# Start-up of the hybrid layer kernel: finer x loading and sum of squares, split parameter loads, tensor-engine warm-up, later trailing attention steps

A Trainium2 kernel in raw Bass, reviewed for correctness before it was run.

## The reference

~~~python
import math
import jax, jax.numpy as jnp
from jax import lax
import numpy as np
D_MODEL = 2048
BATCH = 1
SEQ = 256
DEPTH = 1
CHUNK = 64
Q_BLOCK = 128
FOX_HEADS = 8
FOX_HEAD_DIM = 128
DIFF_HEADS = 8
DIFF_QK_DIM = 64
DIFF_HEAD_DIM = 2 * DIFF_QK_DIM
ROPE_DIM = DIFF_QK_DIM // 4
ROPE_THETA = 500000.0
D_FF = 5504
CONV_WIDTH = 3
EPS = 1e-6
NEG_INF = -1e30
FOX_W = FOX_HEADS * FOX_HEAD_DIM
DIFF_W = DIFF_HEADS * DIFF_HEAD_DIM
MIX_W = FOX_W + DIFF_W
IN_COLS = 3 * FOX_W + FOX_HEADS + 3 * DIFF_W
kernel_name = "hybrid_fox_diffattn_convffn"
def rms_norm(x, g):
    xf = x.astype(jnp.float32)
    y = xf * lax.rsqrt(jnp.mean(xf * xf, axis=-1, keepdims=True) + EPS)
    return (y * g.astype(jnp.float32)).astype(x.dtype)
def partial_rope(x, cos, sin):
    half = ROPE_DIM // 2
    xr, xp = x[..., :ROPE_DIM], x[..., ROPE_DIM:]
    x1, x2 = xr[..., :half], xr[..., half:]
    c = cos[None, :, None, None, :].astype(x.dtype)
    s = sin[None, :, None, None, :].astype(x.dtype)
    rot = jnp.concatenate([x1 * c - x2 * s, x2 * c + x1 * s], axis=-1)
    return jnp.concatenate([rot, xp], axis=-1)
def mixer_layer(x, norm1_g, w_in, b_forget, fox_q_g, fox_k_g, diff_q_g, diff_k_g,
                lam_q1, lam_k1, lam_q2, lam_k2, diff_subln_g, w_out, layer_idx):
    B, S, _ = x.shape
    nb = S // Q_BLOCK
    lambda_init = 0.8 - 0.6 * math.exp(-0.3 * layer_idx)
    h = rms_norm(x, norm1_g)
    proj = h @ w_in
    cuts = [FOX_W, 2 * FOX_W, 3 * FOX_W, 3 * FOX_W + FOX_HEADS,
            3 * FOX_W + FOX_HEADS + DIFF_W, 3 * FOX_W + FOX_HEADS + 2 * DIFF_W]
    fq, fk, fv, flog, dq, dk, dv = jnp.split(proj, cuts, axis=-1)
    pos = jnp.arange(S, dtype=jnp.int32)
    fq = rms_norm(fq.reshape(B, S, FOX_HEADS, FOX_HEAD_DIM), fox_q_g)
    fk = rms_norm(fk.reshape(B, S, FOX_HEADS, FOX_HEAD_DIM), fox_k_g)
    fv = fv.reshape(B, S, FOX_HEADS, FOX_HEAD_DIM)
    log_f = jax.nn.log_sigmoid(flog.astype(jnp.float32) + b_forget.astype(jnp.float32))
    c = jnp.cumsum(log_f, axis=1)
    fq_blk = fq.reshape(B, nb, Q_BLOCK, FOX_HEADS, FOX_HEAD_DIM).transpose(1, 0, 3, 2, 4)
    cq_blk = c.reshape(B, nb, Q_BLOCK, FOX_HEADS).transpose(1, 0, 3, 2)
    fk_h = fk.transpose(0, 2, 1, 3)
    fv_h = fv.transpose(0, 2, 1, 3)
    ck = c.transpose(0, 2, 1)
    inv_freq = ROPE_THETA ** (-jnp.arange(0, ROPE_DIM, 2, dtype=jnp.float32) / ROPE_DIM)
    ang = pos.astype(jnp.float32)[:, None] * inv_freq[None, :]
    cos, sin = jnp.cos(ang), jnp.sin(ang)
    dq = partial_rope(rms_norm(dq.reshape(B, S, DIFF_HEADS, 2, DIFF_QK_DIM), diff_q_g), cos, sin)
    dk = partial_rope(rms_norm(dk.reshape(B, S, DIFF_HEADS, 2, DIFF_QK_DIM), diff_k_g), cos, sin)
    dv_h = dv.reshape(B, S, DIFF_HEADS, DIFF_HEAD_DIM).transpose(0, 2, 1, 3)
    dq_blk = dq.reshape(B, nb, Q_BLOCK, DIFF_HEADS, 2, DIFF_QK_DIM).transpose(1, 0, 3, 4, 2, 5)
    dk_h = dk.transpose(0, 2, 3, 1, 4)
    lam = (jnp.exp(jnp.sum(lam_q1.astype(jnp.float32) * lam_k1.astype(jnp.float32)))
           - jnp.exp(jnp.sum(lam_q2.astype(jnp.float32) * lam_k2.astype(jnp.float32)))
           + lambda_init)
    qpos_blk = pos.reshape(nb, Q_BLOCK)
    fox_scale = FOX_HEAD_DIM ** -0.5
    diff_scale = DIFF_QK_DIM ** -0.5
    def attend_block(args):
        fq_b, cq_b, dq_b, qpos = args
        s_f = jnp.einsum('bhqd,bhkd->bhqk', fq_b, fk_h).astype(jnp.float32) * fox_scale
        s_f = s_f + cq_b[..., :, None] - ck[..., None, :]
        frame_mask = pos[None, :] <= qpos[:, None]
        p_f = jax.nn.softmax(jnp.where(frame_mask, s_f, NEG_INF), axis=-1)
        o_f = jnp.einsum('bhqk,bhkd->bhqd', p_f.astype(fv_h.dtype), fv_h)
        s_d = jnp.einsum('bhcqd,bhckd->bhcqk', dq_b, dk_h).astype(jnp.float32) * diff_scale
        chunk_mask = (pos[None, :] // CHUNK) <= (qpos[:, None] // CHUNK)
        p_d = jax.nn.softmax(jnp.where(chunk_mask, s_d, NEG_INF), axis=-1)
        a_d = p_d[:, :, 0] - lam * p_d[:, :, 1]
        o_d = jnp.einsum('bhqk,bhkd->bhqd', a_d.astype(dv_h.dtype), dv_h)
        o_d = rms_norm(o_d, diff_subln_g) * (1.0 - lambda_init)
        return o_f, o_d
    o_f, o_d = lax.map(attend_block, (fq_blk, cq_blk, dq_blk, qpos_blk))
    o_f = o_f.transpose(1, 0, 3, 2, 4).reshape(B, S, FOX_W)
    o_d = o_d.transpose(1, 0, 3, 2, 4).reshape(B, S, DIFF_W)
    mixed = jnp.concatenate([o_f, o_d], axis=-1)
    return x + mixed @ w_out
def conv_ffn(x, norm2_g, w_up, conv_w, conv_b, w_down):
    h = rms_norm(x, norm2_g)
    u = h @ w_up
    u = lax.conv_general_dilated(
        u, conv_w[:, None, :].astype(u.dtype), window_strides=(1,),
        padding=[(CONV_WIDTH - 1, 0)], dimension_numbers=('NWC', 'WIO', 'NWC'),
        feature_group_count=2 * D_FF) + conv_b
    gate, val = jnp.split(u, 2, axis=-1)
    return x + (jax.nn.silu(gate) * val) @ w_down
def setup_inputs(seed: int = 0) -> dict:
    key = jax.random.key(seed)
    ks = jax.random.split(key, 20)
    f32 = jnp.float32
    nrm = lambda k, shape, s: jax.random.normal(k, shape, f32) * s
    gain = lambda k, shape: 1.0 + 0.02 * jax.random.normal(k, shape, f32)
    return {
        "x": jax.random.normal(ks[0], (BATCH, SEQ, D_MODEL), f32),
        "norm1_g": gain(ks[1], (DEPTH, D_MODEL)),
        "w_in": nrm(ks[2], (DEPTH, D_MODEL, IN_COLS), D_MODEL ** -0.5),
        "b_forget": 3.0 + 0.5 * jax.random.normal(ks[3], (DEPTH, FOX_HEADS), f32),
        "fox_q_g": gain(ks[4], (DEPTH, FOX_HEAD_DIM)),
        "fox_k_g": gain(ks[5], (DEPTH, FOX_HEAD_DIM)),
        "diff_q_g": gain(ks[6], (DEPTH, DIFF_QK_DIM)),
        "diff_k_g": gain(ks[7], (DEPTH, DIFF_QK_DIM)),
        "lam_q1": nrm(ks[8], (DEPTH, DIFF_QK_DIM), 0.1),
        "lam_k1": nrm(ks[9], (DEPTH, DIFF_QK_DIM), 0.1),
        "lam_q2": nrm(ks[10], (DEPTH, DIFF_QK_DIM), 0.1),
        "lam_k2": nrm(ks[11], (DEPTH, DIFF_QK_DIM), 0.1),
        "diff_subln_g": gain(ks[12], (DEPTH, DIFF_HEAD_DIM)),
        "w_out": nrm(ks[13], (DEPTH, MIX_W, D_MODEL), MIX_W ** -0.5),
        "norm2_g": gain(ks[14], (DEPTH, D_MODEL)),
        "w_up": nrm(ks[15], (DEPTH, D_MODEL, 2 * D_FF), D_MODEL ** -0.5),
        "conv_w": nrm(ks[16], (DEPTH, CONV_WIDTH, 2 * D_FF), CONV_WIDTH ** -0.5),
        "conv_b": nrm(ks[17], (DEPTH, 2 * D_FF), 0.02),
        "w_down": nrm(ks[18], (DEPTH, D_FF, D_MODEL), D_FF ** -0.5),
    }
def reference(x, norm1_g, w_in, b_forget, fox_q_g, fox_k_g, diff_q_g, diff_k_g,
              lam_q1, lam_k1, lam_q2, lam_k2, diff_subln_g, w_out, norm2_g,
              w_up, conv_w, conv_b, w_down):
    for l in range(DEPTH):
        x = mixer_layer(x, norm1_g[l], w_in[l], b_forget[l], fox_q_g[l], fox_k_g[l],
                        diff_q_g[l], diff_k_g[l], lam_q1[l], lam_k1[l], lam_q2[l],
                        lam_k2[l], diff_subln_g[l], w_out[l], l)
        x = conv_ffn(x, norm2_g[l], w_up[l], conv_w[l], conv_b[l], w_down[l])
    return x
_drawn_inputs = setup_inputs
def setup_inputs(seed=0):
    import zlib
    import numpy as np
    out = dict(_drawn_inputs(seed))
    spreads = {}
    factors = {'norm1_g': 2.754,
     'fox_q_g': 8.0,
     'fox_k_g': 8.0,
     'diff_q_g': 4.749,
     'diff_k_g': 5.14,
     'lam_k1': 8.0,
     'lam_q2': 8.0,
     'diff_subln_g': 5.8,
     'norm2_g': 4.179,
     'conv_b': 4.385}
    for name, (base, spread) in spreads.items():
        noise = np.random.default_rng([zlib.crc32(name.encode()), seed]).standard_normal(out[name].shape)
        drawn = base * np.exp(spread * noise) if base else spread * noise
        out[name] = __import__('jax').numpy.asarray(drawn.astype(out[name].dtype))
    for name, factor in factors.items():
        out[name] = (out[name] * factor).astype(out[name].dtype)
    return out
~~~

## The kernel before

This version passed the check below.

Parts that the change does not touch are left out, as marked.

~~~python
from contextlib import ExitStack
import numpy as np
import concourse.bass as bass
from concourse import mybir
F32 = mybir.dt.float32
F32R = mybir.dt.float32r
ALU = mybir.AluOpType
ACT = mybir.ActivationFunctionType
AX_X = mybir.AxisListType.X
P = 128
S, D, F = 256, 2048, 5504
H = 8
HD = 128
HEADS = 2 * H
M = S // P
KT = D // P
FT = F // P
QKV = 3 * HD
CHUNK, ROPE_HALF, DQK = 64, 8, 64
EPS = 1e-6
NEG = -1e30
LAMBDA_INIT = 0.2
RING = 4
PW = 1024
W0 = 2 * (QKV + H)
W1 = 2 * QKV
IN_PIECES = 8 * HEADS
OUT_PIECES, UP_PIECES, DOWN_PIECES = KT * KT // 8, 2 * FT * KT // 8, FT * KT // 8
OUT0 = IN_PIECES
UP0 = OUT0 + OUT_PIECES
DOWN0 = UP0 + UP_PIECES
ALL_PIECES = DOWN0 + DOWN_PIECES
OCTET = 8
SROW = P + S
C_ID, C_TRI, C_FM, C_DM, C_COS, C_SIN, C_END = np.cumsum([0, P, 2 * P, SROW, SROW, 64, 64]).tolist()
R_FG, R_DG, R_BF, R_LAM, R_END = np.cumsum([0, 2 * HD, 2 * HD, M * H, 4 * DQK]).tolist()
V_G1, V_G2, V_SG, V_CW, V_END = np.cumsum([0, KT, KT, 1, 8 * FT]).tolist()
B_T, B_S, B_O = 4, 5, 7
FORGET_BANKS = (1, 7, 0)
FOX_AT = dict(turn=2, scores=3, probs=5, values=6)
DIFF_AT = dict(turn=3, scores=4)
TRAIL_AT = dict(probs=0, values=1, norm=2)
FORGET_AT = dict(sums=3, rows=4)
OUT_AT = dict(turn=1, scores=2, probs=4, values=5)
def hybrid_layer_kernel(nc, xT_d, w0_d, win_d, wrest_d, const_d, sel_d, row_d, vec_d, out_d):
    with ExitStack() as ctx:
        def sb(name, cols, dt=F32, parts=P, stack=ctx):
            return stack.enter_context(nc.sbuf_tensor(name, [parts, cols], dt))
        def sem(name):
            return ctx.enter_context(nc.semaphore(name))
        ps = ctx.enter_context(nc.psum_tensor("ps", [P, 8 * 512], F32))
        raw = sb("raw", RING * PW)
        w_hi = sb("w_hi", RING * PW, F32R)
        w_lo = sb("w_lo", RING * PW, F32R)
        xT = sb("xT", KT * S)
        xs = sb("xs", KT * 2 * S, F32R)
        vec = sb("vec", V_END)
        r2bc = sb("r2bc", S)
        sqt = sb("sqt", 2 * S)
        accx = sb("accx", PW)
        ones_mean = sb("ones_mean", P)
        lo_t = sb("lo_t", 2 * S)
        s_t = sb("s_t", 2 * S)
        u_t = sb("u_t", 2 * (S + 2))
        y2_t = sb("y2_t", 2 * S)
        y1_t = sb("y1_t", 2 * S)
        silu_t = sb("silu_t", S)
        a_t = sb("a_t", S)
        xu = sb("xu", 2 * S)
        ms2 = y2_t[:, S:2 * S]
        with ExitStack() as att:
            def sa(name, cols, dt=F32, parts=P):
                return sb(name, cols, dt, parts, att)
            mixed = sa("mixed", KT * 2 * S, F32R)
            bias = sa("bias", H * SROW)
            hbias = sa("hbias", SROW)
            const = sa("const", C_END)
            sel = sa("sel", H * P, F32, H)
            row = sa("row", R_END)
            ones_sub = sa("ones_sub", P)
            ones_one = sa("ones_one", P)
            qkv = sa("qkv", 2 * M * QKV)
            xsq = qkv[:, 0:PW]
            sq = sa("sq", M * 2 * HD)
            qn = sa("qn", M * 2 * HD)
            ss, ss2, rs, rsg, nt8 = [sa(n, 8) for n in ("ss", "ss2", "rs", "rsg", "nt8")]
            rms_in, r1g, nt1 = [sa(n, M) for n in ("rms_in", "r1g", "nt1")]
            oms = sa("oms", S)
            org = sa("org", S)
            rope = sa("rope", 4 * 64)
            qkT = sa("qkT", 512)
            s_sb = sa("s_sb", 2 * SROW)
            mx = sa("mx", 4)
            nmx = sa("nmx", 4)
            lsum = sa("lsum", 4)
            rl = sa("rl", 4)
            rll = sa("rll", 2)
            pd = sa("pd", SROW)
            pT = sa("pT", SROW)
            osq = sa("osq", S)
            ors = sa("ors", S)
            on = sa("on", S)
            r1 = sa("r1", M)
            lamt = sa("lamt", 2 * DQK)
            lams = sa("lams", 4)
            z = sa("z", 6 * M * H)
            cT = sa("cT", S, F32, H)
            cq = sa("cq", M * H)
            sg = sa("sg", 1)
        a_s = sb("a_s", FT * 2 * S, F32R)
        x_landed = [sem(f"x_landed{c}") for c in range(4)]
        raw_landed = [sem(f"raw_landed{s}") for s in range(RING)]
        vec_landed, const_landed = sem("vec_landed"), sem("const_landed")
        row_landed, sel_landed = sem("row_landed"), sem("sel_landed")
        ones_set, pad_set = sem("ones_set"), sem("pad_set")
        r1_in, r1_ln, r1_guess, r1_sq, r1_half = [sem("r1_" + n) for n in ("in", "ln", "guess", "sq", "half")]
        rstd_in, rstd_ln, rstd_guess, rstd_sq = [sem("rstd_" + n) for n in ("in", "ln", "guess", "sq")]
        ors_in, ors_ln, ors_guess, ors_sq, ors_half = [sem("ors_" + n) for n in ("in", "ln", "guess", "sq", "half")]
        r2_in, r2_ln, r2_guess, r2_sq, r2_half = [sem("r2_" + n) for n in ("in", "ln", "guess", "sq", "half")]
        xhi_ready, xs_ready = sem("xhi_ready"), sem("xs_ready")
        xsq_step, xsum_ready, rms1_mm, r1_ready = sem("xsq_step"), sem("xsum_ready"), sem("rms1_mm"), sem("r1_ready")
        hi_ready, split_done, piece_used = sem("hi_ready"), sem("split_done"), sem("piece_used")
        evac_done, z_evac = sem("evac_done"), sem("z_evac")
        sumsq_done, rstd_half, rstd_done, normed = sem("sumsq_done"), sem("rstd_half"), sem("rstd_done"), sem("normed")
        rope_prod, rope_done = sem("rope_prod"), sem("rope_done")
        tp_done, qkT_ready, s_done = sem("tp_done"), sem("qkT_ready"), sem("s_done")
        rowmax_done, negmax_done, exp_done = sem("rowmax_done"), sem("negmax_done"), sem("exp_done")
        recip_done, lrecip_done, map2_done, p_ready = sem("recip_done"), sem("lrecip_done"), sem("map2_done"), sem("p_ready")
# ... lines 129 to 138 left out
        v_lo, v_sum, v_u, v_y2, v_y1, v_y = [sem(f"v_{n}") for n in ("lo", "sum", "u", "y2", "y1", "y")]
        a_done, a_hi, a_lo = sem("a_done"), sem("a_hi"), sem("a_lo")
        ou_done, o_done, stored = sem("ou_done"), sem("o_done"), sem("stored")
        def bank(b, lo=0, n=512):
            return ps[:, b * 512 + lo:b * 512 + lo + n]
        def f32(ap):
            return ap.bitcast(F32)
        def slot(t, s, n=PW, at=0):
            return t[:, s * PW + at:s * PW + at + n]
        def tile(t, i, n=S, width=S, at=0):
            return t[:, bass.ds(i * width + at, n)]
        ident = const[:, C_ID:C_ID + P]
        block = ctx.enter_context(nc.Block())
        @block.sync
        def _(sp):
            for c in range(4):
                w = KT * S // 4
                sp.dma_start(xT[:, c * w:(c + 1) * w], xT_d[:, c * w:(c + 1) * w]).then_inc(x_landed[c], 16)
                sp.dma_start(slot(raw, c, W0), w0_d[c]).then_inc(raw_landed[c], 16)
            for b in range(RING, 8):
                sp.wait_ge(split_done, b - RING + 1)
                sp.dma_start(slot(raw, b % RING, W0), w0_d[b]).then_inc(raw_landed[b % RING], 16)
            with sp.Fori(2, IN_PIECES // RING) as i:
                for b in range(RING):
                    sp.wait_ge(split_done, i * RING + (b - RING + 1))
                    sp.dma_start(slot(raw, b, W1), win_d[bass.ds(i * (RING * P) + (b - 8) * P, P), :]
                                 ).then_inc(raw_landed[b], 16)
            with sp.Fori(IN_PIECES // RING, ALL_PIECES // RING) as i:
                for b in range(RING):
                    sp.wait_ge(split_done, i * RING + (b - RING + 1))
                    sp.dma_start(slot(raw, b), wrest_d[bass.ds(i * (RING * P) + (b - IN_PIECES) * P, P), :]
                                 ).then_inc(raw_landed[b], 16)
            for g in range(ALL_PIECES // RING * RING, ALL_PIECES):
                sp.wait_ge(split_done, g - RING + 1)
                sp.dma_start(slot(raw, g % RING), wrest_d[(g - IN_PIECES) * P:(g - IN_PIECES + 1) * P, :]
                             ).then_inc(raw_landed[g % RING], 16)
            for n in range(KT):
                sp.wait_ge(o_done, n + 1)
                sp.dma_start(out_d[n * P:(n + 1) * P, :], tile(xT, n)).then_inc(stored, 16)
            sp.wait_ge(stored, 16 * KT)
        @block.tensor
        def _(pe):
            def mm3_tokens(p, W, kt, s, k2):
                wh, wl = slot(w_hi, s, W, k2 * W), slot(w_lo, s, W, k2 * W)
                for m in range(M):
                    o = bank(2 * p + m, 0, W)
                    xh = xs[:, kt * 2 * S + m * P:kt * 2 * S + (m + 1) * P]
                    xl = xs[:, kt * 2 * S + S + m * P:kt * 2 * S + S + (m + 1) * P]
                    pe.matmul(o, xh, wh, start=(kt == 0), stop=False, skip_group_check=True)
                    pe.matmul(o, xh, wl, start=False, stop=False, skip_group_check=True)
                    last = pe.matmul(o, xl, wh, start=False, stop=(kt == KT - 1), skip_group_check=True)
# ... lines 190 to 209 left out
            def prob_transposes(f, kind):
# ... lines 211 to 214 left out
                last.then_inc(pt_done, 1)
            def values(f, p, first=False):
                pe.wait_ge(pT_ready, f)
                if not first:
# ... lines 219 to 221 left out
                pe.matmul(bank(B_O, P, P), v[1], pT[:, S:SROW], start=False, stop=True,
                          skip_group_check=True).then_inc(pv_done, 1)
            def subln_sums(f):
                pe.wait_ge(osq_done, f)
                pe.matmul(bank(B_O, S, S), ones_sub[:], osq[:], start=True, stop=True,
                          skip_group_check=True).then_inc(ors_mm, 1)
            def forget_sums():
                pe.wait_ge(nlf_ready, 1)
# ... lines 230 to 237 left out
                pe.matmul(bank(0, S + H, H), ones_one[:], nlf[0], start=False, stop=True,
                          skip_group_check=True).then_inc(c_mm, 1)
            def forget_rows(h):
                if h == 0:
                    pe.wait_ge(sel_landed, 16)
                    pe.wait_ge(c_copied, 1)
                if h >= 3:
                    pe.wait_ge(bias_built, h - 2)
                pe.matmul(bank(FORGET_BANKS[h % 3], 0, S), sel[:, h * P:(h + 1) * P], cT[:], start=True, stop=True,
                          skip_group_check=True).then_inc(cbc_mm, 1)
            def attention_steps(f, p, kind, b, at, first=False):
                if b == at["turn"]:
# ... lines 250 to 261 left out
            def trailing_steps(f, p, b, first=False):
                if b == TRAIL_AT["probs"]:
                    prob_transposes(f - 1, "diff")
                if b == TRAIL_AT["values"]:
                    values(f - 1, p, first)
                if b == TRAIL_AT["norm"]:
                    subln_sums(f - 1)
            def frame(f, par, kind, trail=False, first=False, second=False):
                W = QKV + H if kind is None else QKV
                for b in range(8):
                    pe.wait_ge(split_done, f * 8 + (b + 1))
                    if b == 0 and kind is not None and not first:
                        pe.wait_ge(evac_done, f * 4 - 4)
                    if b == 0 and second:
                        pe.wait_ge(bias_built, H)
                    for k2 in range(2):
                        kt = 2 * b + k2
                        if kind is None:
                            pe.wait_ge(xs_ready, kt + 1)
                        last = mm3_tokens(par, W, kt, b % RING, k2)
                    last.then_inc(piece_used, 1)
                    if trail:
                        trailing_steps(f, par, b, first=second)
                    if kind is not None:
                        attention_steps(f, 1 - par, kind, b, FOX_AT if kind == "fox" else DIFF_AT, first)
            frame(0, 0, None)
            pe.wait_ge(xsum_ready, 1)
            pe.wait_ge(ones_set, 1)
            for m in range(M):
                last = pe.matmul(bank(B_O, m, 1), accx[:, m * P:(m + 1) * P], ones_mean[:, 0:1], start=True, stop=True,
                                 skip_group_check=True)
            last.then_inc(rms1_mm, 1)
            pe.wait_ge(const_landed, 16)
            frame(1, 1, "diff", first=True)
            frame(2, 0, "diff", trail=True, second=True)
            frame(3, 1, "diff", trail=True)
            with pe.Fori(2, H // 2) as i:
                frame(i * 2, 0, "diff", trail=True)
                frame(i * 2 + 1, 1, "diff", trail=True)
            frame(H, 0, "diff", trail=True)
            frame(H + 1, 1, "fox", trail=True)
            with pe.Fori(H // 2 + 1, H) as i:
                frame(i * 2, 0, "fox")
                frame(i * 2 + 1, 1, "fox")
            for b in range(8):
                pe.wait_ge(split_done, OUT0 + b + 1)
                for t in range(8):
                    kt, n = 2 * b + t // 4, t % 4
# ... lines 310 to 312 left out
                    if b == 0 and t == 2:
                        pe.wait_ge(evac_done, 4 * HEADS)
                    if kt == KT - 1 and n == 0:
                        pe.wait_ge(mixlo_done, HEADS)
                    mxt = mixed[:, kt * 2 * S:(kt + 1) * 2 * S]
# ... lines 318 to 320 left out
            def out_pair(i, first):
                for b in range(4):
                    pe.wait_ge(split_done, i * 4 + (OUT0 + 8 + b + 1))
                    if b % 2 == 0 and not first:
                        pe.wait_ge(x1_done, i * 2 + (3 + b // 2))
# ... lines 326 to 333 left out
            def up_pair(i, first):
                for b in range(4):
                    pe.wait_ge(split_done, i * 4 + (UP0 + b + 1))
                    if b % 2 == 0 and not first:
                        pe.wait_ge(v_sum if b else g_sum, i)
# ... lines 339 to 345 left out
                    if first and b == 1:
                        pe.wait_ge(x1sum_done, KT)
                        pe.matmul(bank(0, 0, S), ones_mean[:], accx[:, 0:S], start=True, stop=True,
                                  skip_group_check=True).then_inc(rms2_mm, 1)
            up_pair(0, True)
            with pe.Fori(1, FT) as i:
                up_pair(i, False)
            def down_piece(d, kt, s, edge=None):
                pe.wait_ge(split_done, d + (DOWN0 + 1))
                if edge == "start0":
                    pe.wait_ge(a_lo, FT - 2)
# ... lines 357 to 375 left out
            down_piece(42, 42, 2, "stop")
            down_piece(43, 0, 3, "start1")
            with pe.Fori(11, 21) as j:
                for b in range(4):
                    down_piece(j * 4 + b, j * 4 + (b - FT), b)
            down_piece(84, 41, 0)
            down_piece(85, 42, 1, "stop")
        @block.scalar
        def _(act):
            def split_hi(G, s, round_, w=PW, free=True):
                act.wait_ge(raw_landed[s], round_ * 16)
                if free:
                    act.wait_ge(piece_used, G - (RING - 1))
                act.activation(slot(w_hi, s, w), slot(raw, s, w), ACT.Copy).then_inc(hi_ready, 1)
            def x_hi(kt):
                if kt % 4 == 0:
                    act.wait_ge(x_landed[kt // 4], 16)
                act.activation(xs[:, kt * 2 * S:kt * 2 * S + S], xT[:, kt * S:(kt + 1) * S], ACT.Copy,
                               scale=vec[:, V_G1 + kt:V_G1 + kt + 1]).then_inc(xhi_ready, 1)
            def evacuate(f, par, n=QKV):
                act.wait_ge(piece_used, f * 8 + 8)
                for m in range(M):
                    act.activation(sq[:, m * 2 * HD:(m + 1) * 2 * HD], bank(2 * par + m, 0, 2 * HD),
                                   ACT.Square, scale=r1[:, m:m + 1]).then_inc(evac_done, 1)
                for m in range(M):
                    act.activation(qkv[:, (par * M + m) * QKV:(par * M + m + 1) * QKV], bank(2 * par + m, 0, QKV),
                                   ACT.Copy, scale=r1[:, m:m + 1]).then_inc(evac_done, 1)
            def guess_rsqrt(y, x, x_ready, ln_done, guess, count):
                act.wait_ge(x_ready, count)
                act.activation(y, x, ACT.Ln).then_inc(ln_done, 1)
                act.wait_ge(ln_done, count)
                act.activation(y, y, ACT.Exp, scale=-0.5).then_inc(guess, 1)
# ... lines 408 to 480 left out
            act.preload_act_table_set("natural_log_exp_and_others")
            act.wait_ge(vec_landed, 16)
            for b in range(4):
                x_hi(2 * b)
# ... lines 485 to 498 left out
            def x1_parts(n, par, first=False):
# ... lines 500 to 502 left out
                act.activation(tile(xs, n, S, 2 * S), tile(xT, n), ACT.Copy,
                               scale=tile(vec, n, 1, 1, V_G2)).then_inc(x1hi_done, 1)
                act.activation(sqt[:, par * S:(par + 1) * S], tile(xT, n), ACT.Square).then_inc(x1sq_done, 1)
            for b in range(8):
                split_hi(OUT0 + b + 4, b % RING, OUT0 // RING + 2 + b // 4)
# ... lines 508 to 533 left out
                        conv_tap2(i - 1, False)
                    if b == 1:
                        if first:
                            guess_rsqrt(sqt[:, 0:S], ms2, r2_in, r2_ln, r2_guess, 1)
                        copy_lo(i, b, True, first)
                        if not first:
                            act_hi(i - 1)
                    if b == 2:
                        conv_tap2(i, True)
                    if b == 3:
                        act.wait_ge(g_y, i + 1)
                        if not first:
                            act.wait_ge(a_done, i)
                        act.activation(silu_t[:], y1_t[:, 0:S], ACT.Silu).then_inc(g_silu, 1)
                        copy_lo(i, b, False, first)
            up_frame(0, True)
            with act.Fori(1, FT) as i:
                up_frame(i, False)
            for s in range(4):
                split_hi(DOWN0 + s + 4, s, DOWN0 // RING + 2)
                if s == 0:
                    conv_tap2(FT - 1, False)
                if s == 1:
                    act_hi(FT - 1)
            with act.Fori(1, 20) as j:
                for b in range(4):
                    split_hi(j * 4 + (DOWN0 + b + 4), b, j + (DOWN0 // RING + 2))
            for s in (80, 81):
                split_hi(DOWN0 + s + 4, s % RING, (DOWN0 + s + 4) // RING + 1)
        @block.vector
        def _(dve):
            def split_lo(G, s, w=PW):
                dve.wait_ge(hi_ready, G + 1)
                dve.tensor_tensor(slot(w_lo, s, w), slot(raw, s, w), f32(slot(w_hi, s, w)),
                                  ALU.subtract).then_inc(split_done, 1)
            def x_lo(kt):
                dve.wait_ge(xhi_ready, kt + 1)
                c = kt * 2 * S
                dve.scalar_tensor_tensor(out=xs[:, c + S:c + 2 * S], in0=xT[:, kt * S:(kt + 1) * S],
                                         scalar=vec[:, V_G1 + kt:V_G1 + kt + 1], in1=f32(xs[:, c:c + S]),
                                         op0=ALU.mult, op1=ALU.subtract).then_inc(xs_ready, 1)
            def newton(out, x, y, t, guess, count, sq_done, half_done, done):
                dve.wait_ge(guess, count)
                dve.tensor_tensor(t, y, y, ALU.mult).then_inc(sq_done, 1)
                dve.wait_ge(sq_done, count)
                dve.scalar_tensor_tensor(out=t, in0=x, scalar=-0.5, in1=t, op0=ALU.mult, op1=ALU.mult).then_inc(half_done, 1)
                dve.wait_ge(half_done, count)
                dve.scalar_tensor_tensor(out=out, in0=t, scalar=1.5, in1=y, op0=ALU.add, op1=ALU.mult).then_inc(done, 1)
            def norm_qk(f, p, kind):
                n = 4 if kind == "fox" else 8
                w = 2 * M * HD // n
                dve.wait_ge(evac_done, f * 4 - 2)
                dve.tensor_reduce(ss[:, 0:n], sq[:].rearrange("p (n w) -> p n w", w=w), AX_X,
                                  ALU.add).then_inc(sumsq_done, 1)
                dve.wait_ge(sumsq_done, f)
                dve.tensor_scalar(ss2[:, 0:n], ss[:, 0:n], float(w * EPS), None, ALU.add).then_inc(rstd_in, 1)
                newton(rs[:, 0:n], ss2[:, 0:n], rsg[:, 0:n], nt8[:, 0:n], rstd_guess, f, rstd_sq, rstd_half, rstd_done)
                dve.wait_ge(rstd_done, f)
# ... lines 592 to 601 left out
            def row_maxima(f, kind):
                dve.wait_ge(const_landed, 16)
                if kind == "fox":
                    dve.wait_ge(head_bias, f)
# ... lines 606 to 614 left out
                dve.wait_ge(rowmax_done, f)
                dve.tensor_scalar(nmx[:, 0:n], mx[:, 0:n], -1.0, None, ALU.mult).then_inc(negmax_done, 1)
            def normalise(f, kind):
                dve.wait_ge(exp_done, f)
# ... lines 619 to 621 left out
                if kind == "fox":
# ... lines 623 to 626 left out
                    return
                dve.tensor_scalar(rll[:], rl[:, 2:4], lams[:, 1:2], None, ALU.mult).then_inc(lrecip_done, 1)
                dve.wait_ge(lrecip_done, f)
                for qb in range(2):
# ... lines 631 to 640 left out
            def mean_square_o(f):
                dve.wait_ge(ors_mm, f)
                dve.tensor_scalar(oms[:], bank(B_O, S, S), EPS, None, ALU.add).then_inc(ors_in, 1)
            def norm_o(f):
                newton(ors[:], oms[:], org[:], osq[:], ors_guess, f, ors_sq, ors_half, ors_done)
                dve.wait_ge(ors_done, f)
                dve.scalar_tensor_tensor(out=on[:], in0=bank(B_O, 0, S), scalar=sg[:], in1=ors[:], op0=ALU.mult,
                                         op1=ALU.mult).then_inc(onorm_done, 1)
            def mix_lo(f, kind):
                dve.wait_ge(mixhi_done, f)
# ... lines 651 to 689 left out
            def frame(f, p, kind, next_kind, trail=False, first=False, last=False):
                at = FOX_AT if kind == "fox" else DIFF_AT
                if first:
                    dve.wait_ge(z_evac, M)
                    dve.tensor_tensor(z_part(1), z_part(0), row[:, R_BF:R_BF + M * H], ALU.add).then_inc(z_step, 1)
                    dve.wait_ge(z_step, 1)
                    dve.tensor_scalar(z_part(3), z_part(1), -1.0, None, ALU.mult).then_inc(z_step, 1)
                    dve.wait_ge(z_step, 2)
                    dve.tensor_tensor(z_part(2), z_part(1), z_part(3), ALU.min)
                    dve.tensor_scalar(z_part(0), z_part(1), 0.0, None, ALU.min).then_inc(z_abs, 1)
                for b in range(8):
# ... lines 701 to 709 left out
                    if kind is not None:
                        after_split(f, kind, b, at, trail, first)
            dve.memset(ones_mean[:], 1.0 / D).then_inc(ones_set, 1)
            dve.memset(ones_sub[:], 1.0 / HD)
            dve.memset(ones_one[:], 1.0)
            dve.memset(u_t[:, 0:2], 0.0)
            dve.memset(u_t[:, S + 2:S + 4], 0.0).then_inc(pad_set, 1)
            for b in range(4):
                if b == 0:
                    dve.wait_ge(vec_landed, 16)
                x_lo(2 * b)
                x_lo(2 * b + 1)
# ... lines 722 to 734 left out
            dve.wait_ge(rms1_mm, 1)
            dve.tensor_scalar(rms_in[:, 0:M], bank(B_O, 0, M), EPS, None, ALU.add).then_inc(r1_in, 1)
            newton(r1[:], rms_in[:, 0:M], r1g[:], nt1[:], r1_guess, 1, r1_sq, r1_half, r1_ready)
            dve.wait_ge(lam_exp, 1)
            dve.tensor_tensor(lams[:, 0:1], lams[:, 2:3], lams[:, 3:4], ALU.subtract).then_inc(par_step, 1)
            dve.wait_ge(par_step, 1)
            dve.tensor_scalar(lams[:, 1:2], lams[:, 0:1], LAMBDA_INIT, None, ALU.add).then_inc(lam_ready, 1)
            dve.wait_ge(lam_ready, 1)
            dve.wait_ge(const_landed, 16)
            norm_qk(1, 0, "diff")
            frame(1, 0, "diff", "diff", first=True)
# ... lines 746 to 755 left out
            def x1_tile(n, b, par):
                dve.tensor_tensor(xu[:, par * S:(par + 1) * S], bank(b, S, S), tile(xT, n), ALU.add).then_inc(xu_done, 1)
                dve.wait_ge(xu_done, n + 1)
                dve.tensor_tensor(tile(xT, n), bank(b, 0, S), xu[:, par * S:(par + 1) * S], ALU.add).then_inc(x1_done, 1)
            def x1_lo(n):
                dve.wait_ge(x1hi_done, n + 1)
# ... lines 762 to 781 left out
            def sum_halves(i, gate, first):
# ... lines 783 to 786 left out
                dve.tensor_tensor(s_t[:, off:off + S], bank(6 + (not gate), 0, S), lo_t[:, off:off + S],
                                  ALU.add).then_inc(g_sum if gate else v_sum, 1)
            def conv_taps(i, gate):
                u, off, c = (0, 0, 0) if gate else (S + 2, S, 4)
                y, y1 = (y1_t[:, off:off + S], y2_t[:, off:off + S])
                dve.wait_ge(g_y2 if gate else v_y2, i + 1)
                dve.scalar_tensor_tensor(out=y1, in0=u_t[:, u + 1:u + 1 + S], scalar=tile(vec, i, 1, 8, V_CW + c + 1),
                                         in1=y1, op0=ALU.mult, op1=ALU.add).then_inc(g_y1 if gate else v_y1, 1)
                dve.wait_ge(g_y1 if gate else v_y1, i + 1)
                dve.scalar_tensor_tensor(out=y, in0=u_t[:, u:u + S], scalar=tile(vec, i, 1, 8, V_CW + c),
                                         in1=y1, op0=ALU.mult, op1=ALU.add).then_inc(g_y if gate else v_y, 1)
            def gate_times_value(i):
                dve.wait_ge(v_y, i + 1)
                dve.wait_ge(g_silu, i + 1)
                dve.tensor_tensor(a_t[:], silu_t[:], y1_t[:, S:2 * S], ALU.mult).then_inc(a_done, 1)
            def act_lo(i):
                dve.wait_ge(a_hi, i + 1)
                dve.tensor_tensor(tile(a_s, i, S, 2 * S, S), a_t[:], f32(tile(a_s, i, S, 2 * S)),
                                  ALU.subtract).then_inc(a_lo, 1)
            def up_frame(i, first):
                for b in range(4):
                    split_lo(i * 4 + (UP0 + b + 4), b)
                    if b == 0 and not first:
                        conv_taps(i - 1, False)
                        gate_times_value(i - 1)
                    if b == 1:
                        if first:
                            dve.wait_ge(rms2_mm, 1)
                            dve.tensor_scalar(ms2[:], bank(0, 0, S), EPS, None, ALU.add).then_inc(r2_in, 1)
                            newton(r2bc[:], ms2[:], sqt[:, 0:S], sqt[:, S:2 * S], r2_guess, 1, r2_sq, r2_half, r2_ready)
                        sum_halves(i, True, first)
                        if not first:
                            act_lo(i - 1)
                    if b == 2:
                        conv_taps(i, True)
                    if b == 3:
                        sum_halves(i, False, first)
            up_frame(0, True)
            with dve.Fori(1, FT) as i:
                up_frame(i, False)
            for s in range(4):
                split_lo(DOWN0 + s + 4, s)
                if s == 0:
                    conv_taps(FT - 1, False)
                    gate_times_value(FT - 1)
                if s == 1:
                    act_lo(FT - 1)
            def out_octet(o):
                for n in range(OCTET):
                    t, c = OCTET * o + n, (n % 2) * S
                    dve.tensor_tensor(xu[:, c:c + S], bank(n, S, S), xT[:, t * S:(t + 1) * S], ALU.add).then_inc(ou_done, 1)
                    dve.wait_ge(ou_done, t + 1)
                    dve.tensor_tensor(xT[:, t * S:(t + 1) * S], bank(n, 0, S), xu[:, c:c + S], ALU.add).then_inc(o_done, 1)
            with dve.Fori(1, 10) as j:
                for b in range(4):
                    split_lo(j * 4 + (DOWN0 + b + 4), b)
            for s in (40, 41, 42):
                split_lo(DOWN0 + s + 4, s % RING)
            dve.wait_ge(piece_used, DOWN0 + FT)
            out_octet(0)
            split_lo(DOWN0 + 47, 3)
            with dve.Fori(11, 20) as j:
                for b in range(4):
                    split_lo(j * 4 + (DOWN0 + b + 4), b)
            for s in (80, 81):
                split_lo(DOWN0 + s + 4, s % RING)
            dve.wait_ge(piece_used, DOWN0 + DOWN_PIECES)
            out_octet(1)
        @block.gpsimd
        def _(pool):
            pool.dma_start(vec[:], vec_d).then_inc(vec_landed, 16)
            pool.dma_start(row[:], row_d.partition_broadcast(P)).then_inc(row_landed, 16)
            pool.dma_start(const[:], const_d).then_inc(const_landed, 16)
            pool.dma_start(sel[:], sel_d).then_inc(sel_landed, 16)
            step = 0
            for c in range(4):
                pool.wait_ge(x_landed[c], 16)
                dst = xsq if c else accx[:]
                xc = xT[:, c * PW:(c + 1) * PW]
                if c > 1:
                    pool.wait_ge(xsq_step, step)
                pool.tensor_tensor(dst, xc, xc, ALU.mult).then_inc(xsq_step, 1)
                step += 1
                if c:
                    pool.wait_ge(xsq_step, step)
                    pool.tensor_tensor(accx[:], accx[:], xsq, ALU.add).then_inc(xsq_step, 1)
                    step += 1
            pool.wait_ge(xsq_step, step)
            pool.tensor_tensor(accx[:, 0:512], accx[:, 0:512], accx[:, 512:1024], ALU.add).then_inc(xsq_step, 1)
            pool.wait_ge(xsq_step, step + 1)
            pool.tensor_tensor(accx[:, 0:S], accx[:, 0:S], accx[:, S:2 * S], ALU.add).then_inc(xsum_ready, 1)
            def rotate(f):
                pool.wait_ge(normed, f)
                q4 = qn[:].rearrange("p (n d) -> p n d", d=DQK)
                x1, x2 = q4[:, :, 0:ROPE_HALF], q4[:, :, ROPE_HALF:2 * ROPE_HALF]
                cos = const[:, C_COS:C_COS + 64].rearrange("p (n d) -> p n d", d=ROPE_HALF)
                sin = const[:, C_SIN:C_SIN + 64].rearrange("p (n d) -> p n d", d=ROPE_HALF)
                t = [rope[:, i * 64:(i + 1) * 64].rearrange("p (n d) -> p n d", d=ROPE_HALF) for i in range(4)]
                pool.tensor_tensor(t[0], x1, cos, ALU.mult)
                pool.tensor_tensor(t[1], x2, sin, ALU.mult)
                pool.tensor_tensor(t[2], x2, cos, ALU.mult)
                pool.tensor_tensor(t[3], x1, sin, ALU.mult).then_inc(rope_prod, 1)
                pool.wait_ge(rope_prod, f)
                pool.tensor_tensor(x1, t[0], t[1], ALU.subtract)
                pool.tensor_tensor(x2, t[2], t[3], ALU.add).then_inc(rope_done, 1)
            pool.wait_ge(const_landed, 16)
            with pool.Fori(1, H + 1) as f:
                rotate(f)
# ... lines 895 to 900 left out
            for n in range(2):
                pool.wait_ge(x1sq_done, n + 1)
                if n:
                    pool.wait_ge(x1sum_done, n)
                    pool.tensor_tensor(accx[:, 0:S], accx[:, 0:S], sqt[:, S:2 * S], ALU.add).then_inc(x1sum_done, 1)
                else:
                    pool.tensor_copy(accx[:, 0:S], sqt[:, 0:S]).then_inc(x1sum_done, 1)
            with pool.Fori(1, KT // 2) as i:
                for n in range(2):
                    pool.wait_ge(x1sq_done, i * 2 + (n + 1))
                    pool.wait_ge(x1sum_done, i * 2 + n)
                    pool.tensor_tensor(accx[:, 0:S], accx[:, 0:S], sqt[:, n * S:(n + 1) * S], ALU.add).then_inc(x1sum_done, 1)
            pool.wait_ge(pad_set, 1)
            pool.wait_ge(r2_ready, 1)
            def scale_up(i, gate, first):
                off, u = (0, 2) if gate else (S, S + 4)
                pool.wait_ge(g_sum if gate else v_sum, i + 1)
                if not first:
                    pool.wait_ge(g_y if gate else v_y, i)
                pool.tensor_tensor(u_t[:, u:u + S], s_t[:, off:off + S], r2bc[:], ALU.mult).then_inc(g_u if gate else v_u, 1)
            scale_up(0, True, True)
            scale_up(0, False, True)
# ... lines 923 to 925 left out
def lay_out(x, norm1_g, w_in, b_forget, fox_q_g, fox_k_g, diff_q_g, diff_k_g, lam_q1, lam_k1, lam_q2, lam_k2,
# ... lines 927 to 955 left out
    trig = lambda fn: np.tile(fn(ang).astype(np.float32).reshape(M, P, 1, ROPE_HALF), (1, 1, 4, 1)).transpose(1, 0, 2, 3).reshape(P, -1)
# ... lines 957 to 968 left out
def kernel(**inputs):
# ... lines 970 to 973 left out
    args = [nc.dram_tensor("in_" + n, a.shape, F32, kind="ExternalInput").ap() for n, a in arrays.items()]
    out = nc.dram_tensor("out", (D, S), F32, kind="ExternalOutput").ap()
# ... lines 976 to 979 left out
~~~

## The change

The change shortens the start of the kernel. It loads x in eight pieces of 512 columns interleaved with the first weight pieces, and accumulates the squares for the first norm in a buffer of the same width. The constants and the selector move to the sync queue behind the first weights, and the convolution parameters get their own later load and semaphore. Eight dummy matmuls warm the tensor engine while the first data arrive, and the trailing steps of the differential heads run one piece later in each frame.

~~~diff
--- before.py
+++ after.py
@@ -23,8 +23,10 @@
 RING = 4
 PW = 1024
 W0 = 2 * (QKV + H)
 W1 = 2 * QKV
+WARM_UP = 8
+XW = 2 * S
 IN_PIECES = 8 * HEADS
 OUT_PIECES, UP_PIECES, DOWN_PIECES = KT * KT // 8, 2 * FT * KT // 8, FT * KT // 8
 OUT0 = IN_PIECES
 UP0 = OUT0 + OUT_PIECES
@@ -38,9 +40,9 @@
 B_T, B_S, B_O = 4, 5, 7
 FORGET_BANKS = (1, 7, 0)
 FOX_AT = dict(turn=2, scores=3, probs=5, values=6)
 DIFF_AT = dict(turn=3, scores=4)
-TRAIL_AT = dict(probs=0, values=1, norm=2)
+TRAIL_AT = dict(probs=1, values=2, norm=3)
 FORGET_AT = dict(sums=3, rows=4)
 OUT_AT = dict(turn=1, scores=2, probs=4, values=5)
 def hybrid_layer_kernel(nc, xT_d, w0_d, win_d, wrest_d, const_d, sel_d, row_d, vec_d, out_d):
     with ExitStack() as ctx:
@@ -56,9 +58,9 @@
         xs = sb("xs", KT * 2 * S, F32R)
         vec = sb("vec", V_END)
         r2bc = sb("r2bc", S)
         sqt = sb("sqt", 2 * S)
-        accx = sb("accx", PW)
+        accx = sb("accx", XW)
         ones_mean = sb("ones_mean", P)
         lo_t = sb("lo_t", 2 * S)
         s_t = sb("s_t", 2 * S)
         u_t = sb("u_t", 2 * (S + 2))
@@ -79,9 +81,9 @@
             row = sa("row", R_END)
             ones_sub = sa("ones_sub", P)
             ones_one = sa("ones_one", P)
             qkv = sa("qkv", 2 * M * QKV)
-            xsq = qkv[:, 0:PW]
+            xsq = qkv[:, 0:XW]
             sq = sa("sq", M * 2 * HD)
             qn = sa("qn", M * 2 * HD)
             ss, ss2, rs, rsg, nt8 = [sa(n, 8) for n in ("ss", "ss2", "rs", "rsg", "nt8")]
             rms_in, r1g, nt1 = [sa(n, M) for n in ("rms_in", "r1g", "nt1")]
@@ -107,11 +109,11 @@
             cT = sa("cT", S, F32, H)
             cq = sa("cq", M * H)
             sg = sa("sg", 1)
         a_s = sb("a_s", FT * 2 * S, F32R)
-        x_landed = [sem(f"x_landed{c}") for c in range(4)]
+        x_landed = [sem(f"x_landed{c}") for c in range(8)]
         raw_landed = [sem(f"raw_landed{s}") for s in range(RING)]
-        vec_landed, const_landed = sem("vec_landed"), sem("const_landed")
+        vec_landed, conv_landed, const_landed = sem("vec_landed"), sem("conv_landed"), sem("const_landed")
         row_landed, sel_landed = sem("row_landed"), sem("sel_landed")
         ones_set, pad_set = sem("ones_set"), sem("pad_set")
         r1_in, r1_ln, r1_guess, r1_sq, r1_half = [sem("r1_" + n) for n in ("in", "ln", "guess", "sq", "half")]
         rstd_in, rstd_ln, rstd_guess, rstd_sq = [sem("rstd_" + n) for n in ("in", "ln", "guess", "sq")]
@@ -150,15 +152,15 @@
         ident = const[:, C_ID:C_ID + P]
         block = ctx.enter_context(nc.Block())
         @block.sync
         def _(sp):
-            for c in range(4):
-                w = KT * S // 4
-                sp.dma_start(xT[:, c * w:(c + 1) * w], xT_d[:, c * w:(c + 1) * w]).then_inc(x_landed[c], 16)
-                sp.dma_start(slot(raw, c, W0), w0_d[c]).then_inc(raw_landed[c], 16)
-            for b in range(RING, 8):
-                sp.wait_ge(split_done, b - RING + 1)
-                sp.dma_start(slot(raw, b % RING, W0), w0_d[b]).then_inc(raw_landed[b % RING], 16)
+            for c in range(8):
+                sp.dma_start(xT[:, c * XW:(c + 1) * XW], xT_d[:, c * XW:(c + 1) * XW]).then_inc(x_landed[c], 16)
+                if c >= RING:
+                    sp.wait_ge(split_done, c - RING + 1)
+                sp.dma_start(slot(raw, c % RING, W0), w0_d[c]).then_inc(raw_landed[c % RING], 16)
+            sp.dma_start(const[:], const_d).then_inc(const_landed, 16)
+            sp.dma_start(sel[:], sel_d).then_inc(sel_landed, 16)
             with sp.Fori(2, IN_PIECES // RING) as i:
                 for b in range(RING):
                     sp.wait_ge(split_done, i * RING + (b - RING + 1))
                     sp.dma_start(slot(raw, b, W1), win_d[bass.ds(i * (RING * P) + (b - 8) * P, P), :]
@@ -283,11 +285,13 @@
                     if trail:
                         trailing_steps(f, par, b, first=second)
                     if kind is not None:
                         attention_steps(f, 1 - par, kind, b, FOX_AT if kind == "fox" else DIFF_AT, first)
+            pe.wait_ge(ones_set, 1)
+            for _ in range(WARM_UP):
+                pe.matmul(bank(B_S + 1, 0, P), ones_mean[:], ones_mean[:], start=True, stop=True, skip_group_check=True)
             frame(0, 0, None)
             pe.wait_ge(xsum_ready, 1)
-            pe.wait_ge(ones_set, 1)
             for m in range(M):
                 last = pe.matmul(bank(B_O, m, 1), accx[:, m * P:(m + 1) * P], ones_mean[:, 0:1], start=True, stop=True,
                                  skip_group_check=True)
             last.then_inc(rms1_mm, 1)
@@ -387,10 +391,10 @@
                 if free:
                     act.wait_ge(piece_used, G - (RING - 1))
                 act.activation(slot(w_hi, s, w), slot(raw, s, w), ACT.Copy).then_inc(hi_ready, 1)
             def x_hi(kt):
-                if kt % 4 == 0:
-                    act.wait_ge(x_landed[kt // 4], 16)
+                if kt % 2 == 0:
+                    act.wait_ge(x_landed[kt // 2], 16)
                 act.activation(xs[:, kt * 2 * S:kt * 2 * S + S], xT[:, kt * S:(kt + 1) * S], ACT.Copy,
                                scale=vec[:, V_G1 + kt:V_G1 + kt + 1]).then_inc(xhi_ready, 1)
             def evacuate(f, par, n=QKV):
                 act.wait_ge(piece_used, f * 8 + 8)
@@ -545,8 +549,9 @@
                         if not first:
                             act.wait_ge(a_done, i)
                         act.activation(silu_t[:], y1_t[:, 0:S], ACT.Silu).then_inc(g_silu, 1)
                         copy_lo(i, b, False, first)
+            act.wait_ge(conv_landed, 16)
             up_frame(0, True)
             with act.Fori(1, FT) as i:
                 up_frame(i, False)
             for s in range(4):
@@ -820,8 +825,9 @@
                     if b == 2:
                         conv_taps(i, True)
                     if b == 3:
                         sum_halves(i, False, first)
+            dve.wait_ge(conv_landed, 16)
             up_frame(0, True)
             with dve.Fori(1, FT) as i:
                 up_frame(i, False)
             for s in range(4):
@@ -853,28 +859,21 @@
             dve.wait_ge(piece_used, DOWN0 + DOWN_PIECES)
             out_octet(1)
         @block.gpsimd
         def _(pool):
-            pool.dma_start(vec[:], vec_d).then_inc(vec_landed, 16)
+            pool.dma_start(vec[:, 0:V_CW], vec_d[:, 0:V_CW]).then_inc(vec_landed, 16)
             pool.dma_start(row[:], row_d.partition_broadcast(P)).then_inc(row_landed, 16)
-            pool.dma_start(const[:], const_d).then_inc(const_landed, 16)
-            pool.dma_start(sel[:], sel_d).then_inc(sel_landed, 16)
-            step = 0
-            for c in range(4):
+            pool.dma_start(vec[:, V_CW:V_END], vec_d[:, V_CW:V_END]).then_inc(conv_landed, 16)
+            for c in range(8):
                 pool.wait_ge(x_landed[c], 16)
-                dst = xsq if c else accx[:]
-                xc = xT[:, c * PW:(c + 1) * PW]
+                xc = xT[:, c * XW:(c + 1) * XW]
                 if c > 1:
-                    pool.wait_ge(xsq_step, step)
-                pool.tensor_tensor(dst, xc, xc, ALU.mult).then_inc(xsq_step, 1)
-                step += 1
+                    pool.wait_ge(xsq_step, 2 * c - 2)
+                pool.tensor_tensor(xsq if c else accx[:, 0:XW], xc, xc, ALU.mult).then_inc(xsq_step, 1)
                 if c:
-                    pool.wait_ge(xsq_step, step)
-                    pool.tensor_tensor(accx[:], accx[:], xsq, ALU.add).then_inc(xsq_step, 1)
-                    step += 1
-            pool.wait_ge(xsq_step, step)
-            pool.tensor_tensor(accx[:, 0:512], accx[:, 0:512], accx[:, 512:1024], ALU.add).then_inc(xsq_step, 1)
-            pool.wait_ge(xsq_step, step + 1)
+                    pool.wait_ge(xsq_step, 2 * c)
+                    pool.tensor_tensor(accx[:, 0:XW], accx[:, 0:XW], xsq, ALU.add).then_inc(xsq_step, 1)
+            pool.wait_ge(xsq_step, 15)
             pool.tensor_tensor(accx[:, 0:S], accx[:, 0:S], accx[:, S:2 * S], ALU.add).then_inc(xsum_ready, 1)
             def rotate(f):
                 pool.wait_ge(normed, f)
                 q4 = qn[:].rearrange("p (n d) -> p n d", d=DQK)
~~~

## The check

The check is the build for the chip, then a run in the instruction-level simulator with its race detector on. The run must end, and the outputs must be finite and agree with the reference within bounds. The ways it can end:

A. it passes
B. a data race: two accesses to the same memory (SBUF, PSUM or DRAM) that nothing orders, a PSUM bank conflict among them
C. a semaphore race: a wait that different increments can meet, or an increment or clear that is not ordered with a wait and can change what the wait sees
D. deadlock or hang: instructions wait on each other for ever, whether the build finds the cycle, the simulator stops, or the run times out
E. NaN or inf turns up in an output or on the way
F. wrong values: finite, but they differ from the reference by more than the check allows
G. a read of memory that was never written or still holds another tile's data, or an access out of bounds
H. the build refuses the kernel: no space, an operand or instruction that the hardware rules do not allow, or a check of the builder such as low-precision accumulation
I. the chip stops the program with an error

## The review, before the run

**Pool sum of squares (least trust).** `xsq` is one scratch buffer. For each c from 1 on, the multiply writes it and the add into `accx` reads it.

Increments of `xsq_step`:
- c=0 gives 1.
- c=1 gives 2 (multiply) and 3 (add).
- In general the multiply of c makes the count 2c and its add makes it 2c+1.

The add's `pool.wait_ge(xsq_step, 2 * c)` is right for reading the fresh square. It also covers the previous add into `accx`, at 2c-1. The final `pool.wait_ge(xsq_step, 15)` is right, since 1 + 2·7 = 15.

The wait before the multiply is `pool.wait_ge(xsq_step, 2 * c - 2)`. To overwrite `xsq`, the add of c-1 must have finished, and that is count 2c-1. At c=2 the code waits for 2 where 3 is needed; at c=7 it waits for 12 where 13 is needed. The value 2c-2 is what the add of c-1 itself already waited for, so this wait orders nothing new. The `x_landed[c]` wait concerns only the DMA.

The multiply of c therefore writes `qkv[:, 0:512]` with nothing ordering it after the read by the add of c-1. This happens for c = 2..7.

The old code waited for `step`, which included the add. Elsewhere the kernel also guards same-engine reuse: `xu` has two halves in `out_octet`, and the `ou_done` wait between them orders its reuse. On the chip each Pool core probably finishes its share of the add before its share of the multiply, so values would likely survive. A detector that requires a semaphore for same-engine reuse reports the pair.

**x loads.** Chunk c holds kt 2c and 2c+1, which matches `x_landed[kt // 2]`. Chunks 0 to 4 are issued with no wait. Chunk 5 follows the wait for `split_done` 1, and chunk 7 follows the wait for 3. The first four-trip loops touch only kt 0..7, and pieces 0..3 do not need the later chunks. No cycle is visible.

**Raw ring.** `split_done >= c - RING + 1` before reloading slot c%4 is unchanged.

**accx and xsq sizes.** The two halves of 512 are the even and odd kt sums. The last add folds them into `accx[:, 0:S]`, the only columns PE reads. Evacuation into `qkv` needs r1, which follows `xsum_ready`, so that reuse is ordered.

**vec split.** `V_CW` is 33, so gains and `V_SG` lie in the first load. The convolution columns are read in `conv_tap2` and `conv_taps`. Both engines wait for `conv_landed` before `up_frame(0, True)`. The two writes are disjoint.

**const and sel on sync.** They go out after `split_done` 4, which needs neither. PE, DVE and Pool keep their `const_landed` waits, and `forget_rows` waits for `sel_landed`.

**Warm-up.** `ones_set` is awaited first. The fp32 output is 128 columns of bank 6, which nobody reads until PE itself rewrites it for scores. Repeated PE writes complete in order.

**TRAIL_AT.** On PE, trailing steps precede attention steps in the same b. In frame H+1, `values` at b=2 therefore waits for `pT_ready` before the turn reuses bank 4, and `subln_sums` at b=3 precedes the scores. `values` still precedes `piece_used` of piece 7, so evacuation cannot overwrite v early. The ACT and DVE counterparts are not all shown. A different order there could make a cycle at b=3 or 4, a small risk.

**Numerics and space.** Only the grouping of the squares changes. SBUF use shrinks, and there are five more semaphores.

Chances: A 21%, B 66%, C 2%, D 6%, E 1%, F 1%, G 1%, H 1%, I 1%.

Forecast: B

## The result

The version failed with a data race.

~~~text
RaceCondition: Single-core race (core 0)
WRITE(qkv) without proper synchronization with prior op READ(qkv) which is Pool instruction #11, but this WRITE is only synchronized with Pool instructions through #10.
Prior Instruction I-4655 :  PL TensorTensor wait:S[xsq_step]>=2 out=[dt.float32@accx_set:[[512, 128], [1, 512]]] in=[dt.float32@accx_set:[[512, 128], [1, 512]], dt.float32@qkv_set:[[1536, 128], [1, 512]]] op=AluOpType.add  update:S[xsq_step]++1
Current Instruction I-4658 :  PL TensorTensor wait:S[xsq_step]>=2 out=[dt.float32@qkv_set:[[1536, 128], [1, 512]]] in=[dt.float32@xT_set+1024:[[4096, 128], [1, 512]], dt.float32@xT_set+1024:[[4096, 128], [1, 512]]] op=AluOpType.mult  update:S[xsq_step]++1
~~~

## The repair

A later version passed the same check. Against the failing version:

~~~diff
--- before.py
+++ after.py
@@ -861,19 +861,19 @@
         @block.gpsimd
         def _(pool):
             pool.dma_start(vec[:, 0:V_CW], vec_d[:, 0:V_CW]).then_inc(vec_landed, 16)
             pool.dma_start(row[:], row_d.partition_broadcast(P)).then_inc(row_landed, 16)
             pool.dma_start(vec[:, V_CW:V_END], vec_d[:, V_CW:V_END]).then_inc(conv_landed, 16)
             for c in range(8):
                 pool.wait_ge(x_landed[c], 16)
                 xc = xT[:, c * XW:(c + 1) * XW]
                 if c > 1:
-                    pool.wait_ge(xsq_step, 2 * c - 2)
+                    pool.wait_ge(xsq_step, 2 * c - 1)
                 pool.tensor_tensor(xsq if c else accx[:, 0:XW], xc, xc, ALU.mult).then_inc(xsq_step, 1)
                 if c:
                     pool.wait_ge(xsq_step, 2 * c)
                     pool.tensor_tensor(accx[:, 0:XW], accx[:, 0:XW], xsq, ALU.add).then_inc(xsq_step, 1)
             pool.wait_ge(xsq_step, 15)
             pool.tensor_tensor(accx[:, 0:S], accx[:, 0:S], accx[:, S:2 * S], ALU.add).then_inc(xsum_ready, 1)
             def rotate(f):
                 pool.wait_ge(normed, f)
                 q4 = qn[:].rearrange("p (n d) -> p n d", d=DQK)
~~~

## Why

**The fault.** In the Pool block, `xsq` is a single scratch buffer, the first 512 columns of `qkv`. For each c from 1 on, the multiply writes it and `pool.tensor_tensor(accx[:, 0:XW], accx[:, 0:XW], xsq, ALU.add)` reads it. The multiply of the next trip then overwrites it. The only wait meant to protect that reuse is `pool.wait_ge(xsq_step, 2 * c - 2)`, and it asks for one increment too few.

**The arithmetic.** Every multiply and every add in the loop increments `xsq_step` once; the last add after the loop increments `xsum_ready` instead.

| Event | Count after it |
|---|---|
| multiply c=0, into `accx` | 1 |
| multiply c=1, into `xsq` | 2 |
| add c=1, reads `xsq` | 3 |
| multiply c=2, into `xsq` | 4 |

In general the multiply of c brings the count to 2c and its add to 2c+1. To overwrite `xsq`, the multiply of c needs the add of c-1 to be complete, and that is count 2c-1. The failing line waits for 2c-2, which is only the completion of the multiply of c-1. The add of c-1 had already waited for that same value, so the wait orders nothing new.

**The message.** The prior instruction is an add that reads `qkv_set` and carries `wait:S[xsq_step]>=2`. The add's wait is `2 * c`, so this is c=1. The current instruction is a multiply that reads `xT_set+1024`. With `XW` = 512, an offset of 1024 is c=2, and its wait is 2·2-2 = 2, as printed. Both instructions wait for the same count, so the multiply is ordered after the increment that made 2 and not after the add. This agrees with "only synchronized with Pool instructions through #10" while the read is "#11". Program order on one engine does not satisfy the detector here.

The version before the change waited for `step`, a Python counter that included the add. At c=2 it stood at 3. The closed form that replaced it lost that one.

By the same count c = 3 to 7 have the same gap. The message names only the pair at c=2.

**The repair.** The single changed line is `pool.wait_ge(xsq_step, 2 * c - 1)`. At c=2 it waits for 3 and at c=7 for 13, in each case the increment attached to the add that last read `xsq`. At that point exactly 2c-1 increments have been issued, so the wait can be met only when all earlier squares and adds are complete. It orders the write after the read, so it is a cure and not a way of quieting the check.

The other waits on `xsq_step` were already right and are untouched. `2 * c` covers the fresh square and the previous write of `accx`, and 15 covers the last add (1 + 2·7).

Everything else in the original change is the same in the repaired version, which passed. That covers the eight x pieces, the moved `const` and `sel` loads, the split `vec` load, the warm-up matmuls and the new `TRAIL_AT`. None of them fails this check.

**Not settled.** No run shows whether the failing version would have given wrong values with the detector off.

## On a chip

Harm is unlikely, though it was not run on a chip: the Trainium skill's GPSIMD Engine Reference says each Pool core serves its own 16 partitions of every instruction and starts the next one as soon as it finishes its share of the one before. The add and the multiply both cover all 128 partitions, so the core that overwrites a part of `xsq` is the one that has just finished reading it. That reasoning rests on the page and the code only; the page also warns that consecutive Pool instructions are no barrier between different cores.

## The review in hindsight

The review named the fault and chose the right letter. The deciding step was to give each multiply and add its own count, and then to ask which count the overwrite needs: "that is count 2c-1. At c=2 the code waits for 2 where 3 is needed". That is the pair the tool reported. It also saw that 2c-2 "is what the add of c-1 itself already waited for", and concluded that "this wait orders nothing new".

The comparison with the old `step` counter and with the `ou_done` wait over `xu` supported the view that the reuse of `xsq` here must be ordered by a wait or an explicit drain. That view separated B from A here.

The review left a small deadlock risk open for `TRAIL_AT`, because the matching engine code is not all printed. The passing run of the repaired version closes it. No real flaw shows in the chain of argument.

## What to carry to other kernels

When a running counter of increments is replaced by a closed formula, tabulate the count after every instruction and check each wait against the exact event it must follow. A scratch buffer that one engine other than the tensor engine uses again each trip needs a wait or an explicit drain that covers its last reader as well as its last writer. If two consecutive instructions on one engine wait for the same value of the same semaphore, the second wait adds no ordering between them. The race detector used here reported a write after a read on one engine although program order separated the two.
